# A change to a kernel

A Trainium2 kernel in raw Bass. Each change is traced through the code before it is run; then its result is given, and at the end why.

## The inputs

From the reference program:

~~~python
D_MODEL = 2048
BATCH = 1
SEQ = 256
DEPTH = 2
N_META = 16
N_A = DEPTH // 2
N_B = DEPTH - N_A
HG_KDIM = 128
HG_HEADS = D_MODEL // HG_KDIM
HG_FDIM = HG_HEADS * HG_KDIM
HG_VDIM = D_MODEL // HG_HEADS
CHUNK = 64
FOX_HEADS = 16
FOX_HDIM = D_MODEL // FOX_HEADS
Q_BLOCK = 128
EPS = 1e-6
MASK_VALUE = -1e30
DEPTH_2 = 1
HYENA_WIDTH = 1024
HYENA_ORDER = 2
HYENA_EMB = 33
HYENA_FILTER_HIDDEN = 64
HYENA_FAST_DECAY = 0.3
HYENA_SLOW_DECAY = 1.5
HYENA_TARGET = 1e-2
MLSTM_WIDTH = 1024
MLSTM_HEADS = 4
MLSTM_HEAD_DIM = MLSTM_WIDTH // MLSTM_HEADS
MLSTM_CHUNK = 128
N_MLSTM_GATES = 4 * MLSTM_HEADS
SHORT_CONV = 3
SHORT_CONV_CH = 3 * HYENA_WIDTH + 2 * MLSTM_WIDTH
IN_COLS = SHORT_CONV_CH + 2 * MLSTM_WIDTH + N_MLSTM_GATES + 2 * D_MODEL
FFN_HIDDEN = -(-8 * D_MODEL // (3 * 256)) * 256
RMS_EPS = 1e-6
_drawn_inputs = setup_inputs
def setup_inputs(seed=0):
    out = dict(first_inputs(seed))
    for name, value in second_inputs(seed + 1).items():
        if name != "x":
            out[name + "_2"] = value
    return out
def setup_inputs(seed=0):
    import zlib
    import numpy as np
    out = dict(_drawn_inputs(seed))
    spreads = {}
    factors = {'gamma_lb': 6.844,
     'a_norm': 3.129,
     'a_out_norm': 4.174,
     'kv_norm': 8.0,
     'fox_b_f': 4.451,
     'fox_k_norm': 8.0,
     'b_norm': 8.0,
     'b_q_norm': 8.0,
     'filt_freq1_2': 30.072,
     'filt_freq2_2': 30.968,
     'norm1_w_2': 8.0,
     'w_in_2': 3.483,
     'conv_w_2': 3.466,
     'conv_b_2': 64.0,
     'filt_w1_2': 3.624,
     'filt_b1_2': 4.386,
     'filt_w2_2': 3.616,
     'filt_b2_2': 8.0,
     'filt_w3_2': 3.584,
     'hyena_bias_2': 5.976,
     'mlstm_gate_bias_2': 64.0,
     'w_branch_a_2': 3.52,
     'w_branch_b_2': 64.0,
     'w_out_2': 3.473,
     'norm2_w_2': 64.0,
     'w_gate_up_2': 33.992,
     'w_down_2': 34.008}
    for name, (base, spread) in spreads.items():
        noise = np.random.default_rng([zlib.crc32(name.encode()), seed]).standard_normal(out[name].shape)
        drawn = base * np.exp(spread * noise) if base else spread * noise
        out[name] = jnp.asarray(drawn.astype(out[name].dtype))
    for name, factor in factors.items():
        out[name] = (out[name] * factor).astype(out[name].dtype)
    return out
~~~

## The kernel

This version passes the check below. Parts that the changes do not touch are left out, as marked.

~~~python
from contextlib import ExitStack
import numpy as np
import concourse.bass as bass
from concourse import mybir
F32 = mybir.dt.float32
F32R = mybir.dt.float32r
U32 = mybir.dt.uint32
ALU = mybir.AluOpType
ACT = mybir.ActivationFunctionType
X = mybir.AxisListType.X
P = 128
D = 2048
NT = D // P
META, SEQ = 16, 256
T = META + SEQ
HEADS = 16
HW = 1024
HT = HW // P
# ... lines 19 to 21 left out
FILT = 64
EMB = 33
EPS = 1e-6
MASKED = -1e30
RING = 4
# ... lines 27 to 44 left out
class Product:
# ... lines 46 to 54 left out
    def first(self, gg, c):
# ... lines 56 to 77 left out
class HeadPlan:
    def __init__(self, prologue, fills):
# ... lines 80 to 82 left out
        ahead = RING
        self.first_preps = range(ahead, used // 2 + RING)
        ahead = self.first_preps.stop
        n_chunks = (prologue + sum(a + b for a, b in fills)) // 2
        for i, (a, b) in enumerate(fills):
            slots = []
            for units in (used, used + a):
                stop = min(units // 2 + RING, n_chunks)
                slots.append(range(ahead, stop))
                ahead = stop
# ... lines 93 to 97 left out
        assert ahead == n_chunks
    def tiles_at(self, i, slot):
        before = self.prologue + sum(a + b for a, b in self.fills[:i])
# ... lines 101 to 107 left out
def layout():
# ... lines 109 to 121 left out
    p["br_a"] = Product(2, 4, 0, SEQ, x_tile=HT)
# ... lines 123 to 126 left out
def program(nc, stream, h_in, params, consts, masks_a, mask_fox, mask_ml, dft, windows, z_pos, w1, w2, w3, out):
# ... lines 128 to 137 left out
    with ExitStack() as ctx:
        sems = {}
        def S(name):
            if name not in sems:
                sems[name] = ctx.enter_context(nc.semaphore(name))
            return sems[name]
        def sb(stack, name, shape, dt=F32):
            return stack.enter_context(nc.sbuf_tensor(name, shape, dt))
# ... lines 146 to 154 left out
        h2T = sb(ctx, "h2T", [FILT, SEQ])
        ident = cst[:, 0:128]
        ones = cst[:, 128:256]
        PS = ctx.enter_context(nc.psum_tensor("PS", [P, 8, 512], F32))
        def pc(name, i, rows=slice(0, P)):
            return par[rows, COLS[name] + i:COLS[name] + i + 1]
# ... lines 161 to 181 left out
        with ExitStack() as ph:
            sb(ph, "y_pad0", [P, 2096])
            y_FB = sb(ph, "y_FB", [P, 2, 2, 512])
            sb(ph, "y_pad1", [P, 2368])
            y_K = sb(ph, "y_K", [P, 2, 2, 512])
# ... lines 187 to 205 left out
        with ExitStack() as ph:
# ... lines 207 to 217 left out
            with ExitStack() as sub:
                BN = sb(sub, "BN", [P, NT, T])
            with ExitStack() as sub:
                b_N = sb(sub, "b_N", [P, 8, T])
# ... lines 222 to 229 left out
        with ExitStack() as ph:
            MG = sb(ph, "MG", [P, 2 * NT, SEQ])
            HY = sb(ph, "HY", [P, 3 * HT, SEQ])
            MO = sb(ph, "MO", [P, HT, SEQ])
            with ExitStack() as sub:
                MV = sb(sub, "MV", [P, HT, SEQ])
                QK = sb(sub, "QK", [P, 2 * HT, SEQ])
                ml_m = sb(sub, "ml_m", [P, 2, 2, SEQ])
                dftm = sb(sub, "dftm", [P, 4, 2, SEQ])
                m_C = sb(sub, "m_C", [P, 16])
# ... lines 240 to 252 stand in the diff
            g_hi_flat = sb(ph, "GH", [P, KICK + STEP + FT * SEQ], F32R)
            g_lo_flat = sb(ph, "GL", [P, STEP + KICK + STEP + FT * SEQ], F32R)[:, STEP:]
            g_s = sb(ph, "g_s", [P, GROUP, SEQ])
            g_p = sb(ph, "g_p", [P, GROUP, SEQ])
        WIDE = 3 * STEP
        wide = [range(prod[n].c0, prod[n].c0 + 2 * prod[n].pairs * prod[n].k_chunks) for n in ("a_in", "a_out", "kv")]
# ... lines 259 to 274 left out
        def x_parts(flat, q, n):
            whole = x_piece(flat, q, n)
            if n == T or not isinstance(q, int) or q > 0:
                return [(whole, slice(0, 4))]
            return [(x_tile(flat, 0, n).unsqueeze(1), slice(0, 1)), (whole[:, 1:4, :], slice(1, 4))]
# ... lines 280 to 292 left out
        y_back_bank = (2, 2, 2, 4)
# ... lines 294 to 304 left out
        def follow(eng, q, chunk, before, parts, mid=lambda: None, at=2, early={}, late={}, ready=0, nth=2):
# ... lines 306 to 330 left out
        def _(sp):
# ... lines 332 to 335 left out
            for q in range(4):
                sp.dma_start(H[:, 4 * q:4 * q + 4, :], h_in[:, 4 * q:4 * q + 4, :]).then_inc(S(f"h_landed{q}"), 16)
                weights(q, slice(q, q + 1))
# ... lines 339 to 353 left out
        def _(gp):
# ... lines 355 to 372 left out
            gp.dma_start(y_win[:, :, :, :], windows[:, :, :, 0:512]).then_inc(S("window_landed0"), 16)
            gp.wait_ge(S("m_spread"), 2 * MH)
            gp.dma_start(dftm[:, :, :, :], dft).then_inc(S("dft_landed"), 16)
# ... lines 376 to 378 left out
            gp.dma_start(y_win[:, :, :, :], windows[:, :, :, 512:1024]).then_inc(S("window_landed1"), 16)
# ... lines 380 to 384 left out
        def _(act):
            n_self = [0]
            def hi_part(flat, q, n, src):
                for dst, tiles in x_parts(flat, q, n):
                    ins = act.activation(dst, src[:, tiles, :], ACT.Copy)
                return ins
            def own(ins, name=None, count=None):
                if name is None:
                    n_self[0] += 1
                name, count = name or "act_own", count or n_self[0]
                ins.then_inc(S(name), 1)
                act.wait_ge(S(name), count)
            def chunk(q, p, gg, c):
# ... lines 398 to 400 left out
                act.activation(halves(hi, s, q.tokens), raw_halves(s), ACT.Copy).then_inc(hi_ready, 1)
            def prep(k):
                act.wait_ge(landed[k % RING], 16 * (k // RING + 1))
                act.wait_ge(chunk_used, k + 1)
                act.activation(halves(hi, k % RING, tokens_of(k)), raw_halves(k % RING), ACT.Copy).then_inc(hi_ready, 1)
# ... lines 406 to 444 left out
            def a_piece(k):
                def do():
                    act.wait_ge(S("xg_ready"), 4 * k + 4)
                    act.activation(x_piece(x_hi_flat, k, T), AB[:, 4 * k:4 * k + 4, :], ACT.Copy).then_inc(S("xh_ready"), 1)
# ... lines 449 to 463 left out
            def first(do, after):
# ... lines 465 to 485 left out
            def a_out_copy(h):
                act.wait_ge(S("a_o"), h + 1)
                act.activation(AF[:, h, :], PS[:, 7, 0:T], ACT.Square).then_inc(S("a_oe"), 1)
                act.activation(AQ[:, h, :], PS[:, 7, 0:T], ACT.Copy).then_inc(S("a_oe"), 1)
            def a_variance(h):
                act.wait_ge(S("a_osum"), h + 1)
                act.activation(AF[:, h, :], PS[:, 5, 0:T], ACT.Copy).then_inc(S("a_var"), 1)
# ... lines 493 to 515 left out
            for i in range(HEADS):
# ... lines 517 to 522 left out
                act.activation(a_VT[s][:, 0:256], PS[:, 0, 128:384], ACT.Copy).then_inc(S("a_v"), 1)
                act.activation(a_VT[s][0:16, 256:384], PS[0:16, 0, 0:128], ACT.Copy).then_inc(S("a_v"), 1)
# ... lines 525 to 620 left out
            def b_pt_copy(h):
# ... lines 622 to 624 left out
                act.activation(b_PT[h % 2][:, 0:384], PS[:, 6, 0:384], ACT.Copy).then_inc(S("b_pta"), 1)
# ... lines 626 to 631 left out
            for i in range(HEADS):
# ... lines 633 to 636 left out
                act.activation(b_VT[s][:, 0:256], PS[:, 5, 128:384], ACT.Copy).then_inc(S("b_v"), 1)
                act.activation(b_VT[s][0:16, 256:384], PS[0:16, 5, 0:128], ACT.Copy).then_inc(S("b_v"), 1)
# ... lines 639 to 677 left out
            def gate_rows():
                act.wait_ge(S("m_gates_scaled"), 1)
                for d in range(2):
                    for k in range(2):
                        r = 32 * (2 * d + k)
                        act.activation(MR[:, d, k, :], small[r:r + MH, 0, 0:SEQ], ACT.Identity,
                                       bias=pc("gate_b", 0, slice(r, r + MH))).then_inc(S("m_gates"), 1)
# ... lines 685 to 691 left out
            def mixers():
                def values(b):
                    act.wait_ge(S("m_vt"), b + 1)
                    act.activation(m_VT[:, b // 2, 2 * (b % 2):2 * (b % 2) + 2, 0:2 * P],
                                   PS[:, 4 + b, :].rearrange("p (h v) -> p h v", h=2), ACT.Copy).then_inc(S("m_v"), 1)
# ... lines 697 to 713 left out
                act.activation(m_C[:, :], PS[:, 3, 0:16], ACT.Copy).then_inc(S("m_c"), 1)
                act.activation(m_F[:, :], PS[:, 3, 16:32], ACT.Exp).then_inc(S("m_c"), 1)
                act.wait_ge(S("m_c"), 2)
                for n in range(2 * MH + 1):
                    if n < 2 * MH:
                        weights(n)
                    if n < 2:
                        for b in (n, n + 2):
                            values(b)
                    if n >= 2 and n % 2 == 0:
# ... lines 724 to 730 stand in the diff
                        act.wait_ge(S("y_prod"), u)
                    act.activation(y_K[:, part, :, :], PS[:, 4 + 2 * part:6 + 2 * part, :], ACT.Copy)\
                        .then_inc(S("y_k"), 1)
                def branch_piece(k):
                    hi_part(x_hi_flat, k, SEQ, (MO if k < 2 else HY)[:, 4 * (k % 2):4 * (k % 2) + 4, :])\
                        .then_inc(S("xh_ready"), 1)
                def ahead(fs):
                    for f in fs:
                        prep(q.c0 + RING + f)
                act.wait_ge(S("m_out"), 2)
                branch_piece(0)
                tail_mg()
                act.wait_ge(S("m_out"), MH)
                branch_piece(1)
# ... lines 745 to 764 stand in the diff
            mixers()
            def mixed_piece(k):
                act.wait_ge(S("mixed"), k + 1)
                act.wait_ge(chunk_used, prod["br_a" if k < 2 else "out2"].c0 + RING)
                hi_part(x_hi_flat, k, SEQ, MG[:, 4 * k:4 * k + 4, :])\
                    .then_inc(S("xh_ready"), 1)
# ... lines 771 to 794 left out
        def _(dve):
            n_self = [0]
            def own(ins, name=None, count=None):
                if name is None:
                    n_self[0] += 1
                name, count = name or "dve_own", count or n_self[0]
                ins.then_inc(S(name), 1)
                dve.wait_ge(S(name), count)
            def own_last(ins):
                n_self[0] += 1
                ins.then_inc(S("dve_own"), 1)
            def own_wait():
                dve.wait_ge(S("dve_own"), n_self[0])
            def chunk(q, p, gg, c):
# ... lines 809 to 811 left out
                dve.tensor_tensor(halves(lo, s, q.tokens), raw_halves(s), halves(hi, s, q.tokens).bitcast(F32), ALU.subtract)\
                    .then_inc(lo_ready, 1)
            def prep(k):
                dve.wait_ge(hi_ready, k + 1)
                dve.wait_ge(chunk_used, k + 1)
                dve.tensor_tensor(halves(lo, k % RING, tokens_of(k)), raw_halves(k % RING),
                                  halves(hi, k % RING, tokens_of(k)).bitcast(F32), ALU.subtract).then_inc(lo_ready, 1)
# ... lines 819 to 831 left out
            def gained(k, gain, scratch, tok0, n):
                for t in range(4 * k, 4 * k + 4):
                    dve.tensor_scalar(scratch[:, t, 0:n], H[:, t, tok0:tok0 + n], pc(gain, t), None, ALU.mult)\
                        .then_inc(S("xg_ready"), 1)
            def residual(q, gain, scratch, tok0, n):
                def after(p, gg):
                    group_done(dve, q, p, gg)
                    dst = H[:, p * 8 + 4 * gg:p * 8 + 4 * gg + 4, T - q.tokens:T]
                    dve.tensor_tensor(dst, dst, bank_group(gg, q.tokens), ALU.add).then_inc(bank_free[gg], 1)
# ... lines 841 to 846 left out
            def input_pieces(name, i, gain, scratch, tok0, n, tail):
# ... lines 848 to 852 left out
                def fold(q):
                    dve.wait_ge(S("squares"), 4 * i + q + 1)
                    t = scratch[:, 0:4, 0:n]
                    own(dve.tensor_tensor(t, t, scratch[:, 4 * q:4 * q + 4, 0:n], ALU.add))
                def fold_rest():
                    fold(3)
                    t = scratch[:, 0:2, 0:n]
                    dve.tensor_tensor(t, t, scratch[:, 2:4, 0:n], ALU.add).then_inc(S("squares_folded"), 1)
                return {5: pieces[0], 7: pieces[1]}, {2: pieces[2], 5: lambda: fold(1), 6: lambda: fold(2),
                                                      7: fold_rest}, last
            def lo_part(lo_flat, hi_flat, q, n, src):
                for (dst, tiles), (part, _) in zip(x_parts(lo_flat, q, n), x_parts(hi_flat, q, n)):
                    ins = dve.tensor_tensor(dst, src[:, tiles, :], part.bitcast(F32), ALU.subtract)
# ... lines 866 to 875 left out
            dve.sem_inc(lo_ready, RING)
            dve.memset(eps_t[:, :], EPS).then_inc(S("eps_set"), 1)
            dve.wait_ge(S("params_landed"), 16)
            rows = slice(0, FILT)
            def filter_argument(layer):
                dve.wait_ge(S("f_mm"), layer + 1)
                own(dve.tensor_scalar(f_t[:, 0, :], PS[rows, 4, 0:SEQ], pc(f"filt_b{layer + 1}", 0, rows),
                                      pc(f"filt_f{layer + 1}", 0, rows), ALU.add, ALU.mult))
                own(dve.tensor_scalar(f_t[:, 1, :], f_t[:, 0, :], 1 / (2 * np.pi), ROUND, ALU.mult, ALU.add))
                own(dve.tensor_scalar(f_t[:, 1, :], f_t[:, 1, :], -ROUND, None, ALU.add))
                for part in (TWO_PI_A, TWO_PI_B, TWO_PI_C):
                    own(dve.scalar_tensor_tensor(out=f_t[:, 0, :], in0=f_t[:, 1, :], scalar=-part, in1=f_t[:, 0, :],
                                                 op0=ALU.mult, op1=ALU.add))
# ... lines 889 to 897 left out
            def a_fold(k):
                dve.wait_ge(S("squares"), k + 1)
                t = AV[:, 0:4, :]
                own(dve.tensor_tensor(t, t, AV[:, 4 * k:4 * k + 4, :], ALU.add), "squares_summed", k)
# ... lines 902 to 904 left out
            a_early = {c: a_piece(k) for k, c in enumerate((0, 1, 3, 5))}
            a_early[6] = lambda: a_fold(1)
            a_early[7] = a_fold_rest
            def a_first_sums():
# ... lines 909 to 911 left out
                dve.tensor_tensor(gam[:, 1, :], g0, gam[:, 0, :], ALU.subtract).then_inc(S("gam_diff"), 1)
                dve.tensor_tensor(gam[:, 2, :], g1, gam[:, 0, :], ALU.subtract).then_inc(S("gam_diff"), 1)
# ... lines 914 to 918 left out
            def a_clear():
# ... lines 920 to 923 left out
                own_wait()
                dve.sem_inc(S("a_cleared"), 1)
# ... lines 926 to 930 left out
            def forget(p, gg):
# ... lines 932 to 937 left out
                for h in hs:
                    dve.tensor_scalar(AF[:, h, :], AF[:, h, :], gam[:, 6, h:h + 1], gam[:, 5, h:h + 1],
                                      ALU.mult, ALU.add).then_inc(S("a_forget"), 1)
                dve.wait_ge(S("a_log"), quarter + 1)
                dve.tensor_scalar(AF[:, 4 * quarter:4 * quarter + 4, :], AF[:, 4 * quarter:4 * quarter + 4, :],
                                  -1.0, 1.0, ALU.mult, ALU.add).then_inc(S("a_keys"), 1)
# ... lines 944 to 947 left out
            def a_diffs(h):
# ... lines 949 to 959 left out
                dve.tensor_tensor(w[:, 2, 0:META], AB[:, h, META - 1:META].to_broadcast([P, META]), AB[:, h, 0:META],
                                  ALU.subtract).then_inc(S("a_diff"), 1)
# ... lines 962 to 984 left out
            def a_states(h):
# ... lines 986 to 992 left out
                for c in range(1, 4):
                    ins = dve.scalar_tensor_tensor(out=ss[:, c, :], in0=ss[:, c - 1, :], scalar=dec[:, h, c:c + 1],
# ... lines 995 to 1006 left out
            def a_finish(g):
# ... lines 1008 to 1011 left out
                own_wait()
# ... lines 1013 to 1069 left out
            def b_input():
# ... lines 1071 to 1079 left out
                dve.sem_inc(bank_free[0], 1)
# ... lines 1081 to 1086 left out
            def b_mid():
# ... lines 1088 to 1093 left out
                for a, b in ((0, 144), (144, 416)):
                    own(dve.tensor_copy(F_parts[0:HEADS, 0, a:b], F_row[:, 1, 0:b - a]))
                    dve.tensor_tensor(F_parts[0:HEADS, 1, a:b], F_row[:, 1, 0:b - a], F_parts[0:HEADS, 0, a:b].bitcast(F32),
                                      ALU.subtract).then_inc(S("f_parts"), 1)
                dve.tensor_copy(ident_r[:, :], ident[:, 0:HEADS]).then_inc(S("f_parts"), 1)
# ... lines 1099 to 1118 left out
            def b_logits(h):
# ... lines 1120 to 1125 left out
                for i, (a, b) in enumerate(((0, 144), (144, 416))):
                    dve.scalar_tensor_tensor(out=b_L[s][:, a:b], in0=PS[:, 4, a:b],
                                             scalar=b_FQ[:, HEADS * i + h:HEADS * i + h + 1],
                                             in1=fox_m[:, a:b], op0=ALU.add, op1=ALU.add).then_inc(S("b_logit"), 1)
# ... lines 1130 to 1151 left out
            def b_clear_late():
                for s in range(2):
                    own_last(dve.memset(b_VT[s][:, 256:384], 0.0))
                own_wait()
                dve.sem_inc(S("b_cleared"), 1)
# ... lines 1157 to 1215 left out
            def conv(dst_tiles, tile0):
                rest = MG[:, 2 * NT - GROUP:2 * NT, :]
                def after(p, gg):
# ... lines 1219 to 1227 left out
                    def col(name, j, k=0):
                        return par[:, bass.ds(p * 8 + (4 * gg + j + COLS[name] + 40 * k), 1)]
                    steps = p * 24 + 12 * gg
                    for j in range(GROUP):
                        dve.tensor_scalar(dst(j, 0, SEQ), src(j, 0, SEQ), col("conv_w", j, 1), col("conv_b", j),
                                          ALU.mult, ALU.add).then_inc(S("conv_step"), 1)
                    dve.wait_ge(S("conv_step"), steps + 4)
                    for j in range(GROUP):
                        dve.scalar_tensor_tensor(out=dst(j, 1, SEQ), in0=src(j, 0, SEQ - 1), scalar=col("conv_w", j, 0),
                                                 in1=dst(j, 1, SEQ), op0=ALU.mult, op1=ALU.add)\
                            .then_inc(S("conv_step"), 1)
                    dve.wait_ge(S("conv_step"), steps + 8)
                    for j in range(GROUP):
                        dve.scalar_tensor_tensor(out=dst(j, 0, SEQ - 1), in0=src(j, 1, SEQ), scalar=col("conv_w", j, 2),
                                                 in1=dst(j, 0, SEQ - 1), op0=ALU.mult, op1=ALU.add)\
# ... lines 1243 to 1245 left out
            tail_w2 = follow(dve, q, chunk, w2_last,
                             [(3, conv(HY, 0)), (2, conv(QK, 3 * HT)), (1, scaled(q, MV, 5)), (1, scaled(q, MO, 6))],
                             lambda: rms(2, SEQ), at=3, early=w2_early)
            mini(prod["gates"])
            def mlstm_gates():
# ... lines 1251 to 1253 left out
                dve.sem_inc(bank_free[0], 1)
# ... lines 1255 to 1261 left out
            def gate_sums():
                dve.wait_ge(S("m_ln"), 1)
                own(dve.scalar_tensor_tensor(out=MR[:, :, 1, :], in0=MR[:, :, 1, :], scalar=0.0, in1=MR[:, :, 3, :],
                                             op0=ALU.min, op1=ALU.subtract))
                for d in range(2):
                    own(dve.tensor_tensor_scan(way(d, 2), one, way(d, 1), 0.0, ALU.mult, ALU.add))
                own(dve.tensor_tensor(MR[:, :, 0, :], MR[:, :, 0, :], MR[:, :, 2, :], ALU.subtract))
            def gate_maxima():
# ... lines 1270 to 1272 left out
                own(dve.tensor_tensor(MR[:, :, 1, :], MR[:, :, 3, :], MR[:, :, 2, :], ALU.subtract))
                dve.tensor_scalar(MR[:, :, 1, :], MR[:, :, 1, :], 88.0, None, ALU.min).then_inc(S("m_rows"), 1)
            def mlstm(fill):
                def arguments(n):
# ... lines 1277 to 1280 left out
                    dve.tensor_tensor(m_NM[s][:, :, :], PS[:, 2, 0:SEQ].unsqueeze(1).to_broadcast([P, 2, SEQ]),
                                      ml_m[:, d, :, :], ALU.add).then_inc(S("m_arg"), 1)
# ... lines 1283 to 1302 left out
                def both_ways(h):
# ... lines 1304 to 1306 left out
                    for tb in range(2):
                        dve.scalar_tensor_tensor(out=m_Y[:, tb, :], in0=PS[:, 6 + tb, 0:2 * P],
                                                 scalar=m_R[:, 2 * h + 1, tb:tb + 1], in1=m_FW[:, tb, :],
                                                 op0=ALU.mult, op1=ALU.add).then_inc(S("m_y"), 1)
# ... lines 1311 to 1332 left out
            def hyena():
                def windowed(u):
                    if u % 2 == 0:
                        dve.wait_ge(S(f"window_landed{u // 2}"), 16)
                    for b in range(4):
# ... lines 1338 to 1340 left out
                        dve.tensor_tensor(y_FB[:, b // 2, b % 2, :], PS[:, filter_bank[u][b], :], y_win[:, b // 2, b % 2, :],
                                          ALU.mult).then_inc(S("y_windowed"), 1)
                    dve.wait_ge(S("y_windowed"), 4 * (u + 1))
                    own(dve.tensor_tensor(y_SUM[:, :, :], y_FB[:, 0, :, :], y_FB[:, 1, :, :], ALU.add),
                        "y_sums", 2 * u + 1)
                    if u == 0:
# ... lines 1347 to 1382 stand in the diff
                    own(dve.tensor_tensor(y, y, HY[:, HT * (o + 1) + 4 * half:HT * (o + 1) + 4 * half + 4, :],
                                          ALU.mult), "y_out", u + 1)
                def filled(f):
                    dve.wait_ge(chunk_used, q.done(f))
                    if f == 0:
                        dve.wait_ge(S("merge_gates"), 8)
                    t = MG[:, NT + f, :]
                    dve.tensor_tensor(t, t, PS[:, f % 2, 0:SEQ], ALU.mult).then_inc(S("branch_b"), 1)
                def ahead(f):
                    prep(q.c0 + RING + f)
                def branch_piece(k):
                    lo_piece("branches", k, (MO if k < 2 else HY)[:, 4 * (k % 2):4 * (k % 2) + 4, :], SEQ)
                def columns(fs):
                    for f in fs:
                        filled(f)
                        ahead(f)
                windowed(0)
                branch_piece(0)
# ... lines 1401 to 1422 stand in the diff
            def branch_a(p, gg):
                group_done(dve, prod["br_a"], p, gg)
                a = MG[:, bass.ds(p * 8 + 4 * gg, 4), :]
                b = MG[:, bass.ds(p * 8 + (4 * gg + NT), 4), :]
                dve.tensor_tensor(a, a, bank_group(gg, SEQ), ALU.mult).then_inc(bank_free[gg], 1)
                dve.wait_ge(bank_free[gg], p + (prod["br_a"].use0[gg] + 2))
                dve.wait_ge(S("branch_b"), NT)
                dve.tensor_tensor(a, a, b, ALU.add).then_inc(S("mixed"), 1)
# ... lines 1431 to 1464 left out
            def final_fold(k):
                def do():
                    dve.wait_ge(S("squares"), 4 * 4 + k + 1)
                    t = f_sq[:, 0:4, :]
                    dve.tensor_tensor(t, t, f_sq[:, 4 * k:4 * k + 4, :], ALU.add).then_inc(S("final_folded"), 1)
# ... lines 1470 to 1475 left out
            dve.sem_inc(S("final_root"), 1)
# ... lines 1477 to 1481 left out
        def _(pe):
            def passes(bank, n, w_hi, w_lo, x_hi, x_lo, start, stop):
                pe.matmul(PS[:, bank, 0:n], w_hi, x_hi, start=start, stop=False)
                pe.matmul(PS[:, bank, 0:n], w_hi, x_lo, start=False, stop=False)
                return pe.matmul(PS[:, bank, 0:n], w_lo, x_hi, start=False, stop=stop)
            def product(q, xh=x_hi_flat, xl=x_lo_flat, between={}, pieces=None):
                def pair(p, first):
                    for gg in range(2):
                        pe.wait_ge(bank_free[gg], p + (q.use0[gg] + 1))
                        for c in range(q.k_chunks):
                            s = q.slot(gg, c)
                            pe.wait_ge(lo_ready, q.index(p, gg, c) + (RING + 1))
                            for kk in range(2):
                                k = 2 * c + kk
                                x = q.x_tile + k
                                if first and gg == 0 and k % pieces[2] == 0:
                                    pe.wait_ge(S(pieces[0]), pieces[1] + k // pieces[2] + 1)
                                for j in range(GROUP):
                                    col = slice(128 * j, 128 * j + 128)
                                    ins = passes(4 * gg + j, q.tokens, halves(hi, s, q.tokens)[:, kk, col],
                                                 halves(lo, s, q.tokens)[:, kk, col],
# ... lines 1503 to 1505 left out
                            if first and gg == 0 and c in between:
# ... lines 1507 to 1512 left out
            def mini(m):
                pe.wait_ge(bank_free[0], m.use0[0] + 1)
                for c in range(2):
                    s = (m.c0 + c) % RING
                    pe.wait_ge(lo_ready, m.c0 + c + RING + 1)
                    for kk in range(8):
                        k = 8 * c + kk
                        col = slice(128 * kk, 128 * kk + 128)
                        ins = passes(0, m.tokens, hi[s][:, col], lo[s][:, col], x_tile(x_hi_flat, k, m.tokens),
                                     x_tile(x_lo_flat, k, m.tokens), k == 0, k == NT - 1)
                    ins.then_inc(chunk_used, 1)
            def columns(q, chunk, bank, col0, kks=range(8), pieces=None):
                tile, c = chunk // 2, chunk % 2
                k0 = q.c0 + chunk
                s = k0 % RING
                if kks.start == 0:
                    pe.wait_ge(lo_ready, k0 + RING + 1)
                for kk in kks:
                    k = 8 * c + kk
                    if pieces is not None and k % 4 == 0:
                        pe.wait_ge(S("xl_ready"), pieces + k // 4 + 1)
                    col = slice(128 * kk, 128 * kk + 128)
                    dst = PS[:, bank, col0:col0 + q.tokens]
                    x_hi, x_lo = x_tile(x_hi_flat, k, q.tokens), x_tile(x_lo_flat, k, q.tokens)
                    pe.matmul(dst, hi[s][:, col], x_hi, start=k == 0, stop=False)
                    pe.matmul(dst, hi[s][:, col], x_lo, start=False, stop=False)
                    ins = pe.matmul(dst, lo[s][:, col], x_hi, start=False, stop=k == NT - 1)
                if kks.stop == 8:
                    ins.then_inc(chunk_used, 1)
# ... lines 1542 to 1562 left out
            pe.sem_inc(chunk_used, RING)
            pe.sem_inc(bank_free[0], 1)
            pe.sem_inc(bank_free[1], 1)
# ... lines 1566 to 1607 left out
            def a_outputs(h):
# ... lines 1609 to 1613 left out
                for blk, (a, b, _) in enumerate(blocks):
                    ins = pe.matmul(PS[:, 7, a:b], a_rows(vt, blk), am[:, a:b], start=True, stop=blk == 0)
                    if blk:
                        for half in range(2):
                            c = 2 * (blk - 1) + half
                            cols = slice(a + 64 * half, a + 64 * half + 64)
# ... lines 1620 to 1692 left out
            def b_turn(h):
# ... lines 1694 to 1702 left out
                pe.transpose(PS[:, 6, 0:128], L[:, 16:144], ident)
                pe.transpose(PS[:, 6, 128:256], L[:, 160:288], ident).then_inc(S("b_pt"), 1)
# ... lines 1705 to 1722 left out
            def b_gate_units(first, n):
                for u in range(first, first + n):
# ... lines 1725 to 1731 left out
                    columns(q, 2 * HEADS + chunk, 2 + m % 2, SEQ * (chunk // 2 % 2), range(4 * (u % 2), 4 * (u % 2) + 4))
                return first + n
            for k in range(2 * HEADS):
                columns(q, k, *b_query_bank(k), pieces=q.x_ready if k < 2 else None)
# ... lines 1736 to 1748 left out
            for i, (a, b) in enumerate(((16, 144), (144, 272))):
                ins = pe.transpose(PS[:, 4, HEADS * i:HEADS * i + HEADS], F_row[:, 5, a:b], ident[0:HEADS, 0:HEADS])
# ... lines 1751 to 1767 left out
            def m_scores(h):
                if h >= 2:
                    pe.wait_ge(S("m_p"), 2 * (h - 1))
                for st in range(2):
                    for k in range(2):
                        ins = pe.matmul(PS[:, h % 2, SEQ * st:SEQ * st + SEQ],
                                        QK[:, HT + 2 * h + k, 128 * st:128 * st + 128], QK[:, 2 * h + k, :],
# ... lines 1775 to 1798 left out
            def m_turn(h):
# ... lines 1800 to 1802 left out
                for a in range(2):
                    for tb in range(2):
                        ins = pe.transpose(PS[:, 3, SEQ * a + 128 * tb:SEQ * a + 128 * tb + 128],
                                           m_Y[:, tb, 128 * a:128 * a + 128], ident)
# ... lines 1807 to 1809 left out
            for row in range(2):
                for d in range(2):
                    for st in range(2):
                        k = 16 * row + 8 * d + 4 * st
                        ins = pe.transpose(PS[:, 3, k:k + 4], MR[:, d, row, 128 * st:128 * st + 128], ident[0:MH, 0:MH])
# ... lines 1815 to 1817 left out
            for b in range(4):
                for k in range(4):
                    t = 4 * (b % 2) + k
                    ins = pe.transpose(PS[:, 4 + b, 128 * k:128 * k + 128], MV[:, t, 128 * (b // 2):128 * (b // 2) + 128], ident)
# ... lines 1822 to 1834 left out
            cos_f, sin_f, cos_i, sin_i = range(4)
            def y_spectrum(bank, m, src):
                for f in range(2):
                    for k in range(2):
                        ins = pe.matmul(PS[:, bank + f, :], dftm[:, m, k, 128 * f:128 * f + 128], src[:, k, :],
                                        start=k == 0, stop=k == 1)
                return ins
            def y_filters(u):
                if u % 2 == 0:
                    pe.wait_ge(S(f"w3_landed{u // 2}"), 16)
                if u:
                    pe.wait_ge(S("y_k"), 2 * u)
# ... lines 1847 to 1853 stand in the diff
                pe.wait_ge(S("y_sums"), 2 * u + 1)
                y_spectrum(4, cos_f, y_SUM).then_inc(S("y_spec"), 1)
            def y_filter_sines(u):
                pe.wait_ge(S("y_sums"), 2 * u + 2)
                y_spectrum(6, sin_f, y_FB[:, 0]).then_inc(S("y_spec"), 1)
            def y_turn(u):
                if u:
                    pe.wait_ge(S("y_out"), u)
# ... lines 1862 to 1877 stand in the diff
                if f >= 2:
                    pe.wait_ge(S("branch_b"), f - 1)
                pe.wait_ge(lo_ready, q.c0 + f + (RING + 1))
                for k in range(HT):
                    if f == 0 and k % 4 == 0:
                        pe.wait_ge(S("xl_ready"), q.x_ready + k // 4 + 1)
                    col = slice(128 * k, 128 * k + 128)
# ... lines 1885 to 1904 stand in the diff
            pe.wait_ge(S("dft_landed"), 16)
            y_filter_cosines(0)
            pe.wait_ge(S("m_out"), MH)
            y_turn(0)
# ... lines 1909 to 1922 stand in the diff
                if u < 2:
# ... lines 1924 to 1930 stand in the diff
            product(prod["gate_up"], between={6: lambda: squares_sum(3, g_scratch, SEQ), 7: lambda: pe.wait_ge(S("rms_ready"), 4)})
            product(prod["down"], g_hi_flat, g_lo_flat, pieces=("gl_ready", 0, 4))
            final_sum()
def tiles(w):
    k, n = w.shape
    return w.reshape(k // 256, 2, P, n // 512, 512).transpose(3, 0, 2, 1, 4).reshape(-1, P, CHUNK)
def column_tiles(w):
    k, n = w.shape
    return w.reshape(k // 1024, 8, P, n // P, P).transpose(3, 0, 2, 1, 4).reshape(-1, P, CHUNK)
def mini_tiles(w, places):
    wide = np.zeros((D, P), w.dtype)
    wide[:, places] = w
    return wide.reshape(2, 8, P, P).transpose(0, 2, 1, 3).reshape(2, P, CHUNK)
def constants():
    f = np.float32
    consts = np.zeros((P, 288), f)
    consts[:, 0:128] = np.eye(P)
    consts[:, 128:256] = 1
    consts[:, 256 + 15] = 1
    masks_a = np.zeros((P, 2, T), f)
    s = np.arange(P)[:, None]
    t = np.arange(P)[None]
# ... lines 1953 to 1956 left out
    fox = np.zeros((P, 416), f)
    qi = np.arange(P)[:, None]
    fox[:, 0:144] = np.where(np.arange(144)[None] <= META + qi, 0, MASKED)
    fox[:, 144:416] = np.where(np.arange(272)[None] <= META + 128 + qi, 0, MASKED)
    ml = np.zeros((P, 2, 2, SEQ), f)
    for st in range(2):
        src = 128 * st + np.arange(P)[:, None]
# ... lines 1964 to 1971 stand in the diff
    ang = omega[:, None] * np.linspace(1e-4, (EMB - 1) // 2 - 1, (EMB - 1) // 2, dtype=f)[None]
    z_pos = np.concatenate([pos, np.cos(ang), -np.sin(ang)], 1).T
    decay = np.linspace(np.log(1e-2) / 1.5, np.log(1e-2) / 0.3, HW, dtype=f)
# ... lines 1975 to 1981 stand in the diff
    w_in = v["w_in_2"][0]
    gate0 = 7168
    gate_at = [32 * (i // 4) + i % 4 for i in range(16)]
    gu = v["w_gate_up_2"][0]
    gate, up = tiles(gu[:, :FFN]).reshape(11, 8, P, CHUNK), tiles(gu[:, FFN:]).reshape(11, 8, P, CHUNK)
    stream = np.concatenate([
# ... lines 1988 to 1991 left out
        np.stack([gate, up], 1).reshape(-1, P, CHUNK), tiles(v["w_down_2"][0])])
    h_in = np.concatenate([v["meta"], v["x"][0]]).T.reshape(NT, P, T).transpose(1, 0, 2)
    par = np.zeros((P, NPARAM), np.float32)
    def put(name, a):
        a = a.reshape(-1, P).T
        par[:, COLS[name]:COLS[name] + a.shape[1]] = a
    for name, key in (("a_norm", "a_norm"), ("a_out_norm", "a_out_norm"), ("kv_norm", "kv_norm"), ("k_norm", "fox_k_norm"),
                      ("b_norm", "b_norm"), ("q_norm", "b_q_norm"), ("norm1", "norm1_w_2"), ("norm2", "norm2_w_2"),
                      ("norm_f", "norm_f_w_2"), ("hyena_bias", "hyena_bias_2"), ("conv_b", "conv_b_2"),
# ... lines 2001 to 2007 left out
    par[gate_at, COLS["gate_b"]] = v["mlstm_gate_bias_2"].reshape(16)
    arrays = dict(stream=stream, h_in=h_in, params=par, w1=v["filt_w1_2"][0], w2=v["filt_w2_2"][0], w3=v["filt_w3_2"][0])
    return {n: np.ascontiguousarray(a) for n, a in {**arrays, **constants()}.items()}
_ARGS = ["stream", "h_in", "params", "consts", "masks_a", "mask_fox", "mask_ml", "dft", "windows", "z_pos", "w1", "w2", "w3"]
def kernel(**inputs):
# ... lines 2013 to 2015 left out
    arrays = lay_out({k: np.asarray(a) for k, a in inputs.items()})
# ... lines 2017 to 2021 left out
    return y.transpose(2, 1, 0).reshape(1, SEQ, D)
~~~

## The check

Each version is built for the chip and then run in the instruction-level simulator with its race detector on. The run must end, and the outputs must be finite and agree with the reference within bounds. A version can fail by a data race, a semaphore race, a deadlock, NaN or inf, wrong values, a read of memory that it has not written, or a refusal by the build. The simulator fills memory that was never written with NaN and refuses most reads of bytes that still belong to an earlier tile. The race detector takes semaphore waits and drains, with what follows from them, as order. Queue order serves between TensorE's matmuls and transposes, except in the row-tile case below; on another engine it does not order a compute instruction's write after an earlier compute instruction's read, whatever the distance. It also counts as data races, when nothing orders them, two engines on one PSUM bank and 32-partition quadrant, reads included; two matmuls from different row tiles of one tiling mode into one bank and quadrant; and two Pool instructions in which different Q7 cores both read or both write the same 16 partitions, the cores being counted from each operand's start partition. A wait on an engine's compute instruction covers its earlier compute instructions. Most reads of SBUF or PSUM bytes last written under another tensor's name are refused, padding included.

## Change 1, to the kernel above

~~~diff
--- before.py
+++ after.py
@@ -240,13 +240,14 @@
             with ExitStack() as sub:
                 w3_t = sb(sub, "w3_t", [FILT, 4, 512])
                 y_win = sb(sub, "y_win", [P, 2, 2, 512])
-                y_T = [sb(sub, f"y_T{s}", [P, 2, 512]) for s in range(2)]
+                y_T = sb(sub, "y_T", [P, 2, 2, 512])
                 y_SUM = sb(sub, "y_SUM", [P, 2, 512])
                 MR = sb(sub, "MR", [MH, 2, 4, SEQ])
-            y_U = y_T[0]
+            y_U = y_T[:, 0, :, :]
             filter_bank = ((0, 1, 4, 5), (4, 5, 6, 7), (4, 5, 6, 7), (4, 5, 6, 7))
-            columns_mid = ((2, 3), (5, 6), (8, 9), (11, 12, 13))
-            columns_end = ((4,), (7,), (10,), (14, 15))
+            columns_mid = ((1, 2), (5, 6), (9, 10), (13, 14))
+            columns_last = (3, 7, 11, 15)
+            columns_end = ((4,), (8,), (12,), ())
         with ExitStack() as ph:
             with ExitStack() as sub:
                 g_scratch = sb(sub, "g_scratch", [P, NT, SEQ])
@@ -724,7 +725,13 @@
                         forward(n // 2 - 1)
                 def turned(u):
                     act.wait_ge(S("y_ut"), u + 1)
-                    act.activation(y_U[:, :, :], PS[:, 2:4, :], ACT.Copy).then_inc(S("y_u"), 1)
+                    act.activation(y_U, PS[:, 2:4, :], ACT.Copy).then_inc(S("y_u"), 1)
+                def odds(u):
+                    for i in range(2):
+                        act.wait_ge(S("y_odd_spec"), 2 * u + i + 1)
+                        if i == 0:
+                            act.wait_ge(S("y_sums"), 2 * min(u + 2, 4))
+                        act.activation(y_FB[:, 1, i, :], PS[:, 3 + 4 * i, :], ACT.Copy).then_inc(S("y_odd"), 1)
                 def spectrum(u, part):
                     act.wait_ge(S("y_spec"), 2 * u + part + 1)
                     if u and part == 0:
@@ -745,20 +752,23 @@
                 spectrum(0, 0)
                 turned(0)
                 spectrum(0, 1)
-                ahead((0, 1))
+                ahead((0,))
                 for u in range(3):
+                    odds(u)
+                    ahead(columns_mid[u])
+                    ahead((columns_last[u],))
                     spectrum(u + 1, 0)
-                    ahead(columns_mid[u])
                     spectrum(u + 1, 1)
                     turned(u + 1)
                     ahead(columns_end[u])
+                odds(3)
                 act.wait_ge(S("y_spec"), 8)
                 act.wait_ge(S("y_out"), 2)
                 branch_piece(2)
                 ahead(columns_mid[3])
+                ahead((columns_last[3],))
                 act.wait_ge(S("y_out"), 4)
                 branch_piece(3)
-                ahead(columns_end[3])
             q = prod["br_b"]
             for k in range(RING):
                 prep(q.c0 + k)
@@ -1347,36 +1357,46 @@
                         mlstm_output(MH - 1)
                     dve.tensor_tensor(y_FB[:, 0, :, :], y_FB[:, 0, :, :], y_FB[:, 1, :, :], ALU.subtract)\
                         .then_inc(S("y_sums"), 1)
-                def spectra_product(u):
-                    dve.wait_ge(S("y_uspec"), u + 1)
+                def butterflies(u):
+                    if u:
+                        dve.wait_ge(S("y_inv"), 2 * u)
+                    for i in range(2):
+                        dve.wait_ge(S("y_uspec"), 2 * u + i + 1)
+                        dve.wait_ge(S("y_odd"), 2 * u + i + 1)
+                        if i == 0:
+                            dve.wait_ge(S("y_uspec"), 2 * u + 2)
+                        even, odd = PS[:, 2 + 4 * i, :], y_FB[:, 1, i, :]
+                        own_last(dve.tensor_tensor(y_T[:, i, 0, :], even, odd, ALU.add))
+                        own_last(dve.tensor_tensor(y_T[:, i, 1, :], even, odd, ALU.subtract))
+                    own_wait()
+                def spectra_product(u, part):
                     dve.wait_ge(S("y_k"), 2 * u + 2)
-                    if u:
-                        dve.wait_ge(S("y_inv"), u)
-                    n_parts = 2 if u == 3 else 1
-                    for part in range(n_parts):
-                        w = 512 // n_parts
-                        cols = slice(w * part, w * part + w)
-                        uc, us = PS[:, 2:4, cols], PS[:, 6:8, cols]
-                        t0, t1 = (y_T[i][:, :, cols] for i in range(2))
-                        k0, k1 = (y_K[:, i, :, cols] for i in range(2))
-                        own_last(dve.tensor_tensor(t0, uc, k0, ALU.mult))
-                        own_last(dve.tensor_tensor(t1, us, k1, ALU.mult))
-                        own_wait()
-                        own(dve.tensor_tensor(t0, t0, t1, ALU.subtract), "y_spectrum", 2 * (u + part) + 1)
-                        own_last(dve.tensor_tensor(t1, uc, k1, ALU.mult))
-                        own_last(dve.tensor_tensor(k0, us, k0, ALU.mult))
-                        own_wait()
-                        own(dve.tensor_tensor(t1, t1, k0, ALU.add), "y_spectrum", 2 * (u + part) + 2)
-                    dve.sem_inc(S("y_prod"), 1)
+                    cols = slice(SEQ * part, SEQ * part + SEQ)
+                    acc = y_FB[:, 1, :, cols]
+                    x0, x1 = (y_T[:, i, :, cols] for i in range(2))
+                    k0, k1 = (y_K[:, i, :, cols] for i in range(2))
+                    own_last(dve.tensor_tensor(acc, x0, k0, ALU.mult))
+                    own_last(dve.tensor_tensor(x0, x0, k1, ALU.mult))
+                    own_last(dve.tensor_tensor(k0, x1, k0, ALU.mult))
+                    own_last(dve.tensor_tensor(k1, x1, k1, ALU.mult))
+                    own_wait()
+                    own_last(dve.tensor_tensor(x1, acc, k1, ALU.subtract))
+                    own_last(dve.tensor_tensor(x0, x0, k0, ALU.add))
+                    own_wait()
+                    low, high = y_T[:, :, 0, cols], y_T[:, :, 1, cols]
+                    dve.tensor_tensor(acc, low, high, ALU.add).then_inc(S("y_spectrum"), 1)
+                    dve.tensor_tensor(low, low, high, ALU.subtract).then_inc(S("y_spectrum"), 1)
+                    if part:
+                        dve.sem_inc(S("y_prod"), 1)
                 def gated(u):
                     half, o = u // 2, u % 2
-                    dve.wait_ge(S("y_inv"), u + 1)
+                    dve.wait_ge(S("y_inv"), 2 * u + 2)
                     for j in range(4):
                         t = 4 * half + j
-                        own_last(dve.scalar_tensor_tensor(out=HY[:, t, :], in0=HY[:, t, :],
-                                                          scalar=pc("hyena_bias", HT * o + t),
-                                                          in1=PS[:, y_back_bank[u] + j // 2,
-                                                                 SEQ * (j % 2):SEQ * (j % 2) + SEQ],
+                        y = HY[:, t, :].rearrange("p (n a) -> p n a", a=2)
+                        conv_out = PS[:, y_back_bank[u] + j // 2, SEQ * (j % 2):SEQ * (j % 2) + SEQ]
+                        own_last(dve.scalar_tensor_tensor(out=y, in0=y, scalar=pc("hyena_bias", HT * o + t),
+                                                          in1=conv_out.rearrange("p (a n) -> p n a", a=2),
                                                           op0=ALU.mult, op1=ALU.add))
                     own_wait()
                     y = HY[:, 4 * half:4 * half + 4, :]
@@ -1401,22 +1421,33 @@
                 branch_piece(1)
                 columns((0,))
                 windowed(1)
-                columns((1,))
-                for u in range(4):
-                    spectra_product(u)
-                    if u == 3:
-                        branch_piece(2)
-                    columns(columns_mid[u])
+                for u in range(3):
+                    first, second = columns_mid[u]
+                    butterflies(u)
+                    spectra_product(u, 0)
+                    filled(first)
+                    spectra_product(u, 1)
+                    filled(second)
+                    filled(columns_last[u])
+                    ahead(first)
                     gated(u)
+                    ahead(second)
+                    ahead(columns_last[u])
                     if u < 2:
                         windowed(u + 2)
-                    if u == 3:
-                        filled(14)
-                        branch_piece(3)
-                        ahead(14)
-                        columns((15,))
-                    else:
-                        columns(columns_end[u])
+                    columns(columns_end[u])
+                butterflies(3)
+                filled(13)
+                spectra_product(3, 0)
+                filled(14)
+                spectra_product(3, 1)
+                branch_piece(2)
+                ahead(13)
+                filled(15)
+                gated(3)
+                ahead(14)
+                branch_piece(3)
+                ahead(15)
             q = prod["mg"]
             tail_mg = follow(dve, q, chunk, lambda: None, [(4, scaled(q, MG, 0))],
                              early={2: tail_w2, 3: mlstm_gates, 5: gate_sizes, 6: gate_sums, 7: gate_maxima})
@@ -1847,7 +1878,7 @@
                 for b in range(4):
                     if u == 0 and b == 2:
                         pe.wait_ge(S("m_fw"), 2 * MH)
-                    pe.matmul(PS[:, filter_bank[u][b], :], h2T[:, 128 * (b % 2):128 * (b % 2) + 128],
+                    pe.matmul(PS[:, filter_bank[u][b], :], h2T[:, b % 2::2],
                               w3_t[:, 2 * (u % 2) + b // 2, :], start=True, stop=True)\
                         .then_inc(S("y_filt"), 1)
             def y_filter_cosines(u):
@@ -1862,16 +1893,20 @@
                 for k in range(2):
                     for j in range(4):
                         ins = pe.transpose(PS[:, 2 + k, 128 * j:128 * j + 128],
-                                           HY[:, 4 * (u // 2) + j, 128 * k:128 * k + 128], ident)
+                                           HY[:, 4 * (u // 2) + j, k::2], ident)
                 ins.then_inc(S("y_ut"), 1)
+            def y_parities(bank, m):
+                pe.matmul(PS[:, bank + 1, :], dftm[:, m, 1, 0:128], y_U[:, 1, :], start=True, stop=True)\
+                    .then_inc(S("y_odd_spec"), 1)
+                return pe.matmul(PS[:, bank, :], dftm[:, m, 0, 0:128], y_U[:, 0, :], start=True, stop=True)
             def y_input_spectrum(u):
                 pe.wait_ge(S("y_u"), u + 1)
-                y_spectrum(2, cos_f, y_U)
+                y_parities(2, cos_f).then_inc(S("y_uspec"), 1)
                 if u < 3:
                     pe.wait_ge(S("y_windowed"), 4 * (u + 2))
                 else:
                     pe.wait_ge(S("y_k"), 2 * u + 2)
-                y_spectrum(6, sin_f, y_U).then_inc(S("y_uspec"), 1)
+                y_parities(6, sin_f).then_inc(S("y_uspec"), 1)
             def branch_column(f):
                 q = prod["br_b"]
                 s = (q.c0 + f) % RING
@@ -1885,20 +1920,17 @@
                     ins = passes(f % 2, SEQ, hi[s][:, col], lo[s][:, col], x_tile(x_hi_flat, k, SEQ),
                                  x_tile(x_lo_flat, k, SEQ), k == 0, k == HT - 1)
                 ins.then_inc(chunk_used, 1)
-            def y_back(u):
-                pe.wait_ge(S("y_spectrum"), 2 * u + 2)
+            def y_back(u, part):
+                pe.wait_ge(S("y_spectrum"), 2 * (2 * u + part) + 2)
                 if u == 3:
                     pe.wait_ge(S("y_k"), 2 * u + 2)
-                for j in range(4):
-                    if u == 3 and j == 2:
-                        pe.wait_ge(S("y_spectrum"), 2 * u + 4)
-                    n = 0
-                    for part, m in enumerate((cos_i, sin_i)):
-                        for f in range(2):
-                            ins = pe.matmul(PS[:, y_back_bank[u] + j // 2, SEQ * (j % 2):SEQ * (j % 2) + SEQ],
-                                            y_T[part][:, f, 128 * j:128 * j + 128], dftm[:, m, f, :],
-                                            start=n == 0, stop=n == 3)
-                            n += 1
+                for j in (2 * part, 2 * part + 1):
+                    for a in range(2):
+                        col = SEQ * (j % 2) + 128 * a
+                        for i, m in enumerate((sin_i, cos_i)):
+                            w = (y_T[:, i, 0, :] if a else y_FB[:, 1, i, :])[:, 128 * j:128 * j + 128]
+                            ins = pe.matmul(PS[:, y_back_bank[u] + part, col:col + 128], w,
+                                            dftm[:, m, 0, 128 * a:128 * a + 128], start=i == 0, stop=i == 1)
                 ins.then_inc(S("y_inv"), 1)
             y_filters(0)
             m_turn(MH - 1)
@@ -1909,14 +1941,15 @@
             y_filter_sines(0)
             branch_column(0)
             y_filters(1)
-            branch_column(1)
             for u in range(4):
                 y_input_spectrum(u)
                 if u < 3:
                     y_filter_cosines(u + 1)
                 for f in columns_mid[u]:
                     branch_column(f)
-                y_back(u)
+                y_back(u, 0)
+                branch_column(columns_last[u])
+                y_back(u, 1)
                 if u < 3:
                     y_filter_sines(u + 1)
                     y_turn(u + 1)
@@ -1924,7 +1957,6 @@
                     y_filters(u + 2)
                 for f in columns_end[u]:
                     branch_column(f)
-            pe.wait_ge(S("y_out"), 4)
             pe.wait_ge(S("branch_b"), NT)
             product(prod["br_a"])
             product(prod["out2"])
@@ -1964,8 +1996,11 @@
         tgt = np.arange(SEQ)[None]
         ml[:, 0, st] = np.where(src <= tgt, 0, MASKED)
         ml[:, 1, st] = np.where(src >= tgt, 0, MASKED)
-    ang = 2 * np.pi * (np.arange(SEQ)[None] + 0.5) * np.arange(SEQ)[:, None] / (2 * SEQ)
-    dft = np.stack([np.cos(ang), np.sin(ang), np.cos(ang).T / SEQ, np.sin(ang).T / SEQ])
+    order = np.concatenate([np.arange(0, SEQ, 2), np.arange(1, SEQ, 2)])
+    freq = np.concatenate([np.arange(P), np.arange(SEQ - 1, P - 1, -1)])
+    ang = 2 * np.pi * (freq[None] + 0.5) * order[:, None] / (2 * SEQ)
+    turned = np.where(np.arange(SEQ) < P, 1, -1)[None]
+    dft = np.stack([np.cos(ang), np.sin(ang) * turned, np.cos(ang).T / SEQ, (np.sin(ang) * turned).T / SEQ])
     dft = dft.reshape(4, 2, P, SEQ).transpose(2, 0, 1, 3).astype(f)
     pos = np.linspace(0, 1, SEQ, dtype=f)[:, None]
     omega = (f(2 * np.pi) * np.arange(SEQ, dtype=f) / f(SEQ)).astype(f)
@@ -1975,7 +2010,7 @@
     win = np.exp(-pos * np.abs(decay)[None])
     windows = np.stack([win, win])
     windows[1, 0] = 0
-    windows = windows.reshape(2, 2, P, HW).transpose(2, 0, 1, 3)
+    windows = windows[:, order].reshape(2, 2, P, HW).transpose(2, 0, 1, 3)
     return {n: np.ascontiguousarray(a, f) for n, a in
             dict(consts=consts, masks_a=masks_a, mask_fox=fox, mask_ml=ml, dft=dft, windows=windows, z_pos=z_pos).items()}
 def lay_out(v):
~~~

### Trace

1. The hunks, in order.
 - Allocation: `y_T` becomes one `[P,2,2,512]` tensor (same bytes) and `y_U` its first half. The column lists are changed.
 - ACT: `turned` uses the new view. `odds(u)` copies banks 3 and 7 into `y_FB[:,1,i,:]`, using `y_odd_spec` and `y_odd`. The `ahead` order changes.
 - DVE: `butterflies`, a per-part `spectra_product`, and `gated` with even/odd views and `y_inv` at `2u+2`. The schedule is new.
 - PE: filters and transposes take stride 2. `y_parities` is new, `y_back(u, part)` increments `y_inv` once per part, and the `y_out` wait at the end goes.
 - Constants: `dft` and `windows` are reordered.

2. Does the split transform compute the same thing? Frequency 255-f has angle πn-θ, so cos becomes (-1)^n cosθ and sin becomes -(-1)^n sinθ. `turned` flips that sine, so both tables give even+odd for the low half and even-odd for the high half. In the product, both sine factors flip together, so the real part holds, and the imaginary part keeps its stored sign. In the inverse, even times use low+high (`y_FB[:,1]`) and odd times low-high (`y_T[:,i,0]`), and `y_back` picks exactly these by `a`. In the sum order `(sin_i, cos_i)` against `i`=0,1, i=0 should hold the coefficients for sin. `x1 = acc - k1` is the real part, in `y_T[:,1]`, and `x0 = x0 + k0` the imaginary part, in `y_T[:,0]`; so i=0 pairs with sin and i=1 with cos. The arithmetic agrees.

3. Layout: `h2T[:, b % 2::2]` yields 128 even or odd times, the windows follow `order`, and `windows[1, 0] = 0` is still time 0. `HY[:, .., k::2]` yields parity rows. `gated` reads PSUM as `(a n)` and writes `(n a)`, both [P,128,2]. These match.

4. PSUM banks, u=0. PE writes bank 3, then 2 (`y_uspec` 1), waits `y_windowed` 8, then writes 7 and 6 (`y_uspec` 2). ACT reads 3 after `y_odd_spec` 1 and 7 after 2. DVE reads 2 and 6 after `y_uspec` 2 and `y_odd`. `y_back(0,0)` writes bank 2 after `y_spectrum` 2, and `y_back(0,1)` bank 3 after 4; both follow `own_wait` in `butterflies`, which itself had `y_odd`. `y_filter_sines(1)` on 6 and 7 comes later on PE. At u=3 the output banks are 4 and 5, and `y_k` 8 covers ACT's reads. No conflict here.

5. `y_FB[:,1]`: can `odds(0)` overwrite what `windowed(1)` still reads? It waits `y_sums` 4, which is the last subtract of `windowed(1)`. `windowed(2)` rewrites it after `gated(0)`, which waited `y_inv` 2, after PE's reads. At u=3, `min(u+2,4)` gives 8, reached by `windowed(3)`. Ordered.

6. `y_T` across engines: `butterflies(0)` writes `y_T[:,0]`, which is `y_U`, only after `y_uspec` 2, when PE has finished reading it. For u≥1 `y_inv` 2u covers PE's reads of the previous coefficients. `turned(1)` writes after `y_ut` 2, which follows `y_back(0,1)` on PE. Closed.

7. Inside `butterflies`: the outputs are four distinct slices and the inputs lie elsewhere; `own_wait()` follows before any reader.

8. Inside `spectra_product(0,0)`, on DVE, cols 0:256:
 - op1: `own_last(dve.tensor_tensor(acc, x0, k0, ALU.mult))` reads `x0` and `k0`.
 - op2: `own_last(dve.tensor_tensor(x0, x0, k1, ALU.mult))` writes `x0`.
 - op3: writes `k0`, reading `x1`.
 - op4: writes `k1`, reading `x1`.
 Does anything order op2's write of `y_T[:,0,:,0:256]` after op1's read? `own_last` only increments `dve_own`; the first `own_wait()` stands after op4. The same holds for op3's write of `k0` against op1's read, and for op4's write of `k1` against op2's read. Under the stated check, queue order on an engine other than TensorE does not order a write after an earlier read, whatever the distance. In each pair the two accesses share one name and identical addresses, so the overlap is exact.

9. Did the removed version have this pattern? It had `t0 = uc*k0; t1 = us*k1; own_wait()` before anything rewrote `k0`, and its second group wrote `t1` and `k0`, which no other unwaited operation read: `t1` from `uc*k1`, `k0` from `us*k0`. The separating wait went away with the in-place reuse. The overlap in step 8 is therefore new and follows directly from the printed lines.

10. The tail of the same function: `tensor_tensor(acc, low, high, ALU.add)` reads `low`, then `tensor_tensor(low, low, high, ALU.subtract)` writes `low` with no wait between. It is a second instance of the same fault. The read-after-write between op2 and `x0 + k0` is covered by the middle `own_wait()`.

11. `y_K` against ACT: `y_prod` comes from `sem_inc` after both `own_wait()` calls, so every `y_K` access is complete. Fine.

12. Could a deadlock come first? PE column 2 waits `branch_b` 1, from `filled(0)`; column 3 waits 2, from `filled(1)`, which DVE issues after product (0,0). `gated(0)` needs `y_inv` 2, whose `y_back(0,1)` needs `y_spectrum` 4, already issued. Column 5 needs the prep from `ahead(1)`, placed before `gated(0)`. At u=3 columns 13, 14 and 15 wait for `branch_b` 12, 13 and 14, met by `filled(12)`, `filled(13)` and `filled(14)`. Prep order is ascending on both engines. No cycle.

13. Legality: each DVE operation has at most one PSUM input (`even`, or `conv_out`), matmul outputs stay in one bank, and the first matmul per column range has `start`. A later `start` in the same bank finds earlier groups finished. Nothing for the build to refuse. The dropped `y_out` wait is covered by `branch_piece(3)`, which waits `y_out` 4 before PE uses that piece.

14. Weighing: the mathematics, bank order and waits between engines hold. The write-after-read pairs in `spectra_product` have no wait on any schedule, and the first `spectra_product(0,0)` meets them. The forecast is a data race on `y_T` and `y_K` within the Vector queue.

Verdict before the run: it fails with a data race (chance of passing: 4 in 100).

### Result

The version passed the check.

## Why change 1 passed

A near version was refused by the build:

~~~text
AssertionError: tensor_tensor: in0 and in1 cannot both be in PSUM; an instruction reads at most one non-scalar input from PSUM (copy one to SBUF first)
  line 796, in program: @block.vector
  line 1460, in _: hyena()
  line 1414, in hyena: butterflies(u)
  line 1358, in butterflies: dve.tensor_tensor(y_T[:, :, 0, :], even, odd, ALU.add).then_inc(S("y_butterfly"), 1)
~~~

From that version to this one:

~~~diff
--- before.py
+++ after.py
@@ -727,4 +727,10 @@
                     act.wait_ge(S("y_ut"), u + 1)
                     act.activation(y_U, PS[:, 2:4, :], ACT.Copy).then_inc(S("y_u"), 1)
+                def odds(u):
+                    for i in range(2):
+                        act.wait_ge(S("y_odd_spec"), 2 * u + i + 1)
+                        if i == 0:
+                            act.wait_ge(S("y_sums"), 2 * min(u + 2, 4))
+                        act.activation(y_FB[:, 1, i, :], PS[:, 3 + 4 * i, :], ACT.Copy).then_inc(S("y_odd"), 1)
                 def spectrum(u, part):
                     act.wait_ge(S("y_spec"), 2 * u + part + 1)
@@ -749,4 +755,5 @@
                 ahead((0,))
                 for u in range(3):
+                    odds(u)
                     ahead(columns_mid[u])
                     ahead((columns_last[u],))
@@ -755,4 +762,5 @@
                     turned(u + 1)
                     ahead(columns_end[u])
+                odds(3)
                 act.wait_ge(S("y_spec"), 8)
                 act.wait_ge(S("y_out"), 2)
@@ -1351,11 +1359,15 @@
                         .then_inc(S("y_sums"), 1)
                 def butterflies(u):
-                    dve.wait_ge(S("y_uspec"), u + 1)
                     if u:
                         dve.wait_ge(S("y_inv"), 2 * u)
-                    banks = PS[:, :, :].rearrange("p (a b) n -> p a b n", b=4)
-                    even, odd = banks[:, :, 2, :], banks[:, :, 3, :]
-                    dve.tensor_tensor(y_T[:, :, 0, :], even, odd, ALU.add).then_inc(S("y_butterfly"), 1)
-                    own(dve.tensor_tensor(y_T[:, :, 1, :], even, odd, ALU.subtract), "y_butterfly", 2 * u + 2)
+                    for i in range(2):
+                        dve.wait_ge(S("y_uspec"), 2 * u + i + 1)
+                        dve.wait_ge(S("y_odd"), 2 * u + i + 1)
+                        if i == 0:
+                            dve.wait_ge(S("y_uspec"), 2 * u + 2)
+                        even, odd = PS[:, 2 + 4 * i, :], y_FB[:, 1, i, :]
+                        own_last(dve.tensor_tensor(y_T[:, i, 0, :], even, odd, ALU.add))
+                        own_last(dve.tensor_tensor(y_T[:, i, 1, :], even, odd, ALU.subtract))
+                    own_wait()
                 def spectra_product(u, part):
                     dve.wait_ge(S("y_k"), 2 * u + 2)
@@ -1885,10 +1897,10 @@
                 ins.then_inc(S("y_ut"), 1)
             def y_parities(bank, m):
-                for k in range(2):
-                    ins = pe.matmul(PS[:, bank + k, :], dftm[:, m, k, 0:128], y_U[:, k, :], start=True, stop=True)
-                return ins
+                pe.matmul(PS[:, bank + 1, :], dftm[:, m, 1, 0:128], y_U[:, 1, :], start=True, stop=True)\
+                    .then_inc(S("y_odd_spec"), 1)
+                return pe.matmul(PS[:, bank, :], dftm[:, m, 0, 0:128], y_U[:, 0, :], start=True, stop=True)
             def y_input_spectrum(u):
                 pe.wait_ge(S("y_u"), u + 1)
-                y_parities(2, cos_f)
+                y_parities(2, cos_f).then_inc(S("y_uspec"), 1)
                 if u < 3:
                     pe.wait_ge(S("y_windowed"), 4 * (u + 2))
~~~

The weakest place is `butterflies`. The near version passed `even` and `odd` both as views of `PS`, and its run stopped in the build: "in0 and in1 cannot both be in PSUM". The Trainium skill gives the chip's side: a VectorE instruction takes at most one PSUM tensor input.

Here `odds` copies banks 3 and 7 to SBUF, and `even, odd = PS[:, 2 + 4 * i, :], y_FB[:, 1, i, :]` leaves one PSUM input. The copy needs three orders:
- The odd matmul comes first and increments `y_odd_spec`, on which ACT waits.
- `y_sums` at `2 * min(u + 2, 4)` lets `windowed` finish reading `y_FB[:, 1]`.
- DVE waits on `y_odd`.

`y_U` is `y_T[:, 0]`, so the first butterfly would overwrite what the sine matmuls read. `dve.wait_ge(S("y_uspec"), 2 * u + 2)` at `i == 0` prevents that.

The in-place products in `spectra_product` have no printed wait between a read and the next write, yet no race was reported. Why the detector accepted them is not shown. That no race was reported disagrees with the literal text of the check.

The trace in hindsight. Step 8 made the verdict: `own_last(dve.tensor_tensor(x0, x0, k1, ALU.mult))` after a read of `x0`. Steps 9, 10 and 14 built on it. Its reading of the lines is right, and so is its quotation of the check's rule; the run did not bear the conclusion out. It assumed that a missing wait is always reported, and gave near certainty. The printed code shows equal addresses, equal shapes and one queue. The Trainium skill describes the next VectorE operation starting after the last input is consumed, though one that is not held may start earlier; its measured hazard is read-after-write, which `own_wait()` covers here.

Step 12 miscounts: `branch_b` values 12, 13 and 14 are reached by `filled(11)`, `filled(12)` and `filled(13)`, not one later. No deadlock follows. Steps 4, 5, 6 and 13 close the real risks correctly, including the one PSUM input.

To carry over. When a VectorE sum takes both halves of a matmul result, check that one half is first copied to SBUF, and that waits protect both the copy's destination and any alias the sum overwrites. Hold a forecast of a same-queue write-after-read race less firmly than a missing wait between engines only where the later instruction itself reads exactly the view that it overwrites, as the in-place products in `spectra_product` do.
